# A change to a kernel

A Trainium2 kernel in raw Bass. Each change is traced through the code before it is run; then its result is given, and at the end why.

## The inputs

From the reference program:

~~~python
D_MODEL = 1024
BATCH = 1
SEQ = 512
DEPTH = 1
D_A = D_MODEL
K_A = 3
D_B = D_MODEL
K_B = 31
N_MEM = 256
N_HEADS = 4
HEAD_DIM = D_MODEL // N_HEADS
D_ATT = N_HEADS * HEAD_DIM
N_BRANCH = 3
D_FF = 2816
K_F = 3
EPS = 1e-6
IN_SPLITS = (3 * D_A, 3 * D_A + 2 * D_B, 3 * D_A + 2 * D_B + D_ATT)
D_IN = 3 * D_A + 2 * D_B + D_ATT + N_BRANCH * D_MODEL
N_MIXERS = 4
NEG = -1e30
BIG = 1e30
T5_BUCKETS = 32
T5_MAX_DIST = 128
ATTN_HEADS = 16
HEAD_DIM_2 = D_MODEL // ATTN_HEADS
KV_HEADS = 4
GQA = ATTN_HEADS // KV_HEADS
Q_BLOCK = 128
SWA_WINDOW = 128
RWKV_HEAD = 64
RWKV_HEADS = D_MODEL // RWKV_HEAD
RWKV_LORA_W = 64
RWKV_LORA_A = 64
RWKV_GN_EPS = 64e-5
NSA_CMP_LEN = 32
NSA_CMP_STRIDE = 16
NSA_CMP_HIDDEN = 128
NSA_SEL_LEN = 64
NSA_TOPK = 16
NSA_WINDOW = 512
NSA_SEL_QCHUNK = 64
LRU_WIDTH = 1280
LRU_BLOCKS = 16
LRU_BLOCK = LRU_WIDTH // LRU_BLOCKS
LRU_C = 8.0
CONV_WIDTH = 4
_drawn_inputs = setup_inputs
def setup_inputs(seed=0):
    out = dict(first_inputs(seed))
    for name, value in second_inputs(seed + 1).items():
        if name != "x":
            out[name + "_2"] = value
    return out
def setup_inputs(seed=0):
    import zlib
    import numpy as np
    out = dict(_drawn_inputs(seed))
    spreads = {}
    factors = {'norm_mix_g': 2.859,
     'norm_mem_g': 8.0,
     'b_gate': 8.0,
     'conv_b_bias': 4.177,
     'ln_b_g': 7.733,
     'ln_b_b': 8.0,
     'norm_ffn_g': 4.333,
     'norm_final_g': 2.913,
     'norm_g_2': 5.023,
     'a_sinks_2': 33.825}
    for name, (base, spread) in spreads.items():
        noise = np.random.default_rng([zlib.crc32(name.encode()), seed]).standard_normal(out[name].shape)
        drawn = base * np.exp(spread * noise) if base else spread * noise
        out[name] = __import__('jax').numpy.asarray(drawn.astype(out[name].dtype))
    for name, factor in factors.items():
        out[name] = (out[name] * factor).astype(out[name].dtype)
    return out
~~~

## The kernel

This version passes the check below. Parts that the changes do not touch are left out, as marked.

~~~python
from contextlib import ExitStack
import concourse.bass as bass
from concourse import mybir
F32 = mybir.dt.float32
F32R = mybir.dt.float32r
ALU = mybir.AluOpType
ACT = mybir.ActivationFunctionType
AX_X = mybir.AxisListType.X
P = 128
SEQ = 512
D = 1024
KT = D // P
MEM = 256
TAPS = 31
F_TILES = 22
HEADS_A, HEADS_B, KV_B = 4, 16, 4
WINDOW = 128
EPS = 1e-6
NEG = -1e30
UNIT = KT * P
SLOTS = 4
R_KV = 0
R_LONG = 4
R_Q = 8
R_SHORT = 10
R_MIX_A = 16
R_MIX_C = 20
R_MIX_B = 24
R_OUT = 28
R_UP = 30
R_DOWN = 41
R_QKV = 47
R_Z = 50
R_LAST = 52
ROUNDS = 54
DOWN_SKIPS = 4
X_TILES = (7, 8, 9, 10, 11, 12, 13, 14)
X_SQUARES = {1: (0, 1), 2: (2, 3), 3: (4, 5), 4: (6, 7)}
X_ROOT = 6
CONV_LONG = (5, 4)
CONV_Q = 5
CONV_SHORT = (6, 0, 2, 6, 0, 4)
CONV_A = 5
CONV_ENDS = 3
LN_MEAN = 4
LN_CENTRE = {5: (0, 1), 6: (2, 3), 7: (4, 5), 8: (6, 7)}
LN_TOTAL = 9
LN_ROOT = 10
LN_TILES = {11: (0, 1), 12: (2, 3), 13: (4, 5), 14: (6, 7)}
Z_BANK = 3
PARAMS = {}
# ... lines 52 to 57 left out
N_PARAMS = _at
N_MEM, N_X, N_LN, N_FFN, N_FINAL, N_LAST = range(6)
def build(nc, weights, x, mem, params, consts, table, onehot, out):
    with ExitStack() as ctx:
        base = 16512
        top = [0]
        def sb(name, shape, dt, kb=None):
            n = 4
            for v in shape[1:]:
                n *= v
            if kb is None:
                at = TEMPS + top[0]
                top[0] += (n + 31) // 32 * 32
            else:
                at = int(kb * 1024)
            return nc.alloc_sbuf_tensor_at(name, shape, dt, offset=base + at)
        TEMPS = 185 * 1024
        def sem(name):
            return ctx.enter_context(nc.semaphore(name))
# ... lines 77 to 89 left out
        ya_low = sb("ya_low", [P, KT, SEQ], F32R, 145)
        yb_high = sb("yb_high", [P, KT, SEQ], F32R, 129)
        yb_low = sb("yb_low", [P, KT, SEQ], F32R, 145)
        mem_in = sb("mem_in", [P, KT, MEM], F32, 161)
        k_mem = sb("k_mem", [P, KT, MEM], F32, 161)
        v_mem = sb("v_mem", [P, 2, D], F32, 169)
        merged = sb("merged", [P, KT, SEQ], F32, 161)
        m_high = sb("m_high", [P, KT, SEQ], F32R, 97)
        m_low = sb("m_low", [P, KT, SEQ], F32R, 113)
        x1 = sb("x1", [P, KT, SEQ], F32, 80)
        f_high = sb("f_high", [P, F_TILES, SEQ], F32R, 97)
        f_low = sb("f_low", [P, F_TILES, SEQ], F32R, 141)
        x2 = sb("x2", [P, KT, SEQ], F32, 48)
        bias = sb("bias", [P, HEADS_B, 2 * P], F32, 113)
        y_res = sb("y_res", [P, KT, SEQ], F32, 97)
        xn_high = sb("xn_high", [P, KT, SEQ], F32R, 80)
        xn_low = sb("xn_low", [P, KT, SEQ], F32R, 64)
        q2 = sb("q2", [P, KT, SEQ], F32, 129)
        k2 = sb("k2", [P, 2, SEQ], F32, 145)
        v2 = sb("v2", [P, 4, 2 * P], F32, 149)
        z = sb("z", [P, KT, SEQ], F32, 153)
        o2 = sb("o2", [P, KT, SEQ], F32, 48)
        o2_high = sb("o2_high", [P, KT, SEQ], F32R, 129)
        o2_low = sb("o2_low", [P, KT, SEQ], F32R, 48)
        x3 = sb("x3", [P, KT, SEQ], F32, 80)
# ... lines 115 to 127 left out
        square = sb("square", [P, 2, SEQ], F32)
# ... lines 129 to 131 left out
        small = sb("small", [P, 6, 4], F32)
# ... lines 133 to 141 left out
        ffn_y = [gate[:, 0, :], gate[:, 1, :], conv_acc, conv_sum]
# ... lines 143 to 149 left out
        ones, ident = ones_sb[:, :], ident_sb[:, :]
        def col(name, j):
            return par[:, bass.ds(j + PARAMS[name], 1)]
        acc = ctx.enter_context(nc.psum_tensor("acc", [P, SLOTS, SEQ], F32))
        side = ctx.enter_context(nc.psum_tensor("side", [P, 4, SEQ], F32))
        strip_dram = nc.dram_tensor("strip_dram", [HEADS_B, 3 * P], F32, kind="Internal")
        rows_dram = nc.dram_tensor("rows_dram", [P, HEADS_B * 3 * P], F32, kind="Internal")
# ... lines 157 to 159 left out
        unit_done = sem("unit_done")
        taken = [sem(f"result_taken{s}") for s in range(SLOTS)]
# ... lines 162 to 174 left out
        rstd_ready = sem("rstd_ready")
        scaled = sem("scaled")
        act_high = sem("act_high")
        act_low = sem("act_low")
# ... lines 179 to 204 left out
        ffn_first = sem("ffn_first")
# ... lines 206 to 213 left out
        strip_stored = sem("strip_stored")
        bias_landed = sem("bias_landed")
        gain2_done = sem("gain2_done")
        gained_cleared = sem("gained_cleared")
        gained_squared = sem("gained_squared")
        gained_added = sem("gained_added")
        gained_stat = sem("gained_stat")
        second_step = sem("second_step")
        root2_done = sem("root2_done")
        rstd2_ready = sem("rstd2_ready")
        rstd2_kept = sem("rstd2_kept")
        rstd_mem_kept = sem("rstd_mem_kept")
        y_ready = sem("y_ready")
        sw_scores = sem("sw_scores")
        sw_step = sem("sw_step")
        sw_minus = sem("sw_minus")
        sw_sum = sem("sw_sum")
        sw_recip = sem("sw_recip")
        sw_exp = sem("sw_exp")
        sw_ready = sem("sw_ready")
        sw_turned = sem("sw_turned")
        sw_turned_act = sem("sw_turned_act")
        sw_turned_dve = sem("sw_turned_dve")
        sw_pv = sem("sw_pv")
        sw_out = sem("sw_out")
# ... lines 239 to 244 left out
        def uses(m, s):
            if not isinstance(m, int) or m < R_QKV:
                return m
            if m < R_LAST:
                return m - DOWN_SKIPS
            return R_Z - DOWN_SKIPS + m - R_LAST + (KT if s == Z_BANK else 0)
        def stats(norm, n):
            return (slice(4, 4 + n), 2) if norm == N_MEM else (slice(0, n), 3)
        def at_least(eng, s, n):
            if not isinstance(n, int) or n > 0:
                eng.wait_ge(s, n)
        def older(step):
            return sum(1 for t in range(step) if t % 8 >= 2)
        GATE_EARLY = {10: 0, 11: 1, 12: 2, 13: 3}
        def take_window(act, it):
            p, n = it // 4, it % 4
            act.wait_ge(sw_pv, it + 1)
            act.activation(o2[:, 4 * p:4 * p + 4, n * P:(n + 1) * P],
                           acc[:, 2, :].rearrange("p (r c) -> p r c", r=4), ACT.Copy).then_inc(sw_out, 1)
        block = ctx.enter_context(nc.Block())
        @block.sync
# ... lines 266 to 310 left out
        def _(act):
            def round_high(m, s):
                if isinstance(m, int) and m >= ROUNDS:
                    return
                act.wait_ge(landed[s], 16 * m + 16)
                at_least(act, unit_done, 4 * m + (s - 3))
                act.activation(w_high[:, s, :], raw[s][:, :], ACT.Copy).then_inc(weight_high, 1)
            def ahead(m, s):
                round_high(m + (s + 2) // 4, (s + 2) % 4)
            def squares(norm, k, src, width, *waits):
                n = KT * norm + k
                for w in waits:
                    act.wait_ge(*w)
                at_least(act, square_added, n - 1)
                act.activation(square[:, k % 2, 0:width], src, ACT.Square).then_inc(squared, 1)
            def root(norm, n=SEQ // P):
                cols, _ = stats(norm, n)
                act.wait_ge(recip_done, norm + 1)
                act.activation(root_col[:, cols], stat_col[:, cols], ACT.Sqrt).then_inc(root_done, 1)
            def high_tiles(first, high, width):
                for k in range(KT):
                    act.wait_ge(scaled, first - KT + k + 1)
                    act.activation(high[:, k, :], part[:, k % 2, 0:width], ACT.Copy).then_inc(act_high, 1)
            def gate_of(m, half, bias_col=None):
                act.wait_ge(unit_done, 4 * m + (2 * half + 1))
                at_least(act, taken[2 * half + 1], m)
                act.activation(gate[:, half, :], acc[:, 2 * half, :], ACT.Sigmoid,
                               bias=0.0 if bias_col is None else bias_col).then_inc(taken[2 * half], 1)
            def x_high(k):
                act.wait_ge(scaled, k + 1)
                act.activation(h_high[:, k, :], part[:, k % 2, :], ACT.Copy).then_inc(act_high, 1)
# ... lines 342 to 382 left out
            def attend(head, stage):
# ... lines 384 to 390 left out
                if stage == 4:
                    act.wait_ge(probs_turned, head + 1)
                    at_least(act, pv_done, head)
                    act.activation(probs_t[:, 0, :], side[:, 2, :], ACT.Copy).then_inc(turned_act, 1)
                if stage == 0 and head:
                    head -= 1
# ... lines 397 to 400 left out
            def short_body(i):
                for e in range(12):
# ... lines 403 to 405 left out
                    if what == 0:
                        act.wait_ge(unit_done, 4 * m + (s + 1))
                        at_least(act, short_step, 4 * tile - 3)
                        if tile == 0:
                            act.wait_ge(taken[1], R_SHORT)
                        act.activation(short_c, acc[:, s, :], ACT.Copy).then_inc(taken[s], 1)
                    if what == 2:
                        act.wait_ge(short_step, 4 * tile + 4)
# ... lines 414 to 417 left out
            attend(HEADS_A, 0)
            def mix_round(m, first, branch, extra=None):
                for s in range(SLOTS):
                    ahead(m, s)
                    if s % 2 == 1:
                        gate_of(m, s // 2, col("gate_b", 2 * m + (s // 2 - 2 * first + KT * branch)))
                    if extra:
                        extra(m, s)
            def merge_high(m, s):
                if s % 2 == 1:
                    j = 2 * m + (s // 2 - 2 * R_MIX_B)
                    act.wait_ge(merge_done, j + (KT + 1))
                    act.activation(m_high[:, j, :], merged[:, j, :], ACT.Copy).then_inc(merged_high, 1)
            with act.Fori(R_MIX_A, R_MIX_C) as m:
                mix_round(m, R_MIX_A, 0)
            def ln_work(m, s):
# ... lines 434 to 437 left out
                if i == LN_ROOT:
                    root(N_LN)
                for k in LN_TILES.get(i, ()):
                    act.wait_ge(ln_scaled, k + 1)
                    act.activation(part[:, k % 2, :], part[:, k % 2, :], ACT.Silu, bias=col("ln_b", k),
                                   scale=col("ln_g", k)).then_inc(ln_silu, 1)
                    act.wait_ge(ln_silu, k + 1)
                    act.activation(yb_high[:, k, :], part[:, k % 2, :], ACT.Copy).then_inc(ln_high, 1)
            for m in range(R_MIX_C, R_MIX_B):
                mix_round(m, R_MIX_C, 2, ln_work)
            with act.Fori(R_MIX_B, R_OUT) as m:
                mix_round(m, R_MIX_B, 1, merge_high)
            def residual_round(m, first, norm, src):
                for s in range(SLOTS):
                    ahead(m, s)
                    n = 4 * m + (s - 4 * first)
                    act.wait_ge(taken[s], uses(first, s) + 1 + (m - first))
                    at_least(act, square_added, n + (KT * norm - 1))
                    act.activation(square[:, s % 2, :], src[:, n, :], ACT.Square).then_inc(squared, 1)
            with act.Fori(R_OUT, R_UP) as m:
                residual_round(m, R_OUT, N_FFN, x1)
            root(N_FFN)
            high_tiles(2 * KT, h_high, SEQ)
            def up_round(m):
                for s in range(SLOTS):
                    ahead(m, s)
                    half = s // 2
                    j = 2 * m + (half - 2 * R_UP)
                    w = 3 * j + (3 * F_TILES * (s % 2) + 2)
                    act.wait_ge(unit_done, 4 * m + (s + 1))
                    at_least(act, ffn_mul, 2 * m + (half - 2 * R_UP - 1))
                    act.activation(ffn_y[s], acc[:, s, :], ACT.Copy, scale=col("ffn_w", w)).then_inc(ffn_first, 1)
                    if s % 2 == 1:
                        act.wait_ge(taken[s - 1], m + 1)
                        act.activation(ffn_y[s - 1], ffn_y[s - 1], ACT.Silu).then_inc(ffn_silu, 1)
                        act.wait_ge(ffn_mul, j + 1)
                        act.activation(f_high[:, j, :], part[:, half, :], ACT.Copy).then_inc(ffn_high, 1)
            up_round(R_UP)
            with act.Fori(R_UP + 1, R_DOWN) as m:
                up_round(m)
            def down_body(i):
                for e in range(12):
                    m, s, n = 3 * i + (R_DOWN + e // 4), e % 4, 4 * i + e // 3
                    ahead(m, s)
                    if e % 3 == 2:
                        act.wait_ge(taken[e // 3], i + (R_DOWN + 1))
                        at_least(act, square_added, n + (KT * N_FINAL - 1))
                        act.activation(square[:, e // 3 % 2, :], x2[:, n, :], ACT.Square).then_inc(squared, 1)
                        at_least(act, gained_added, n - 1)
                        act.activation(gate[:, e // 3 % 2, :], x2[:, n, :], ACT.Square, scale=col("g_final", n))\
                           .then_inc(gained_squared, 1)
                        act.activation(xn_high[:, n, :], x2[:, n, :], ACT.Copy, scale=gain2[:, n:n + 1])\
                           .then_inc(act_high, 1)
# ... lines 491 to 501 left out
            act.wait_ge(root2_done, 1)
            act.wait_ge(unit_done, 4 * R_Z)
            for t in range(4):
                v = act.activation(v2[:, t, :], acc[:, 2 + t // 2, 2 * P * (t % 2):2 * P * (t % 2 + 1)], ACT.Copy,
# ... lines 506 to 508 left out
            def exps(step):
                lo = 0 if step % 8 >= 2 else P
                pr, sm = sw_probs[step % 3], sw_small[step % 3]
                act.wait_ge(sw_minus, step + 1)
                act.wait_ge(sw_step, 6 * step + 6)
                for r in range(4):
                    act.activation(pr[:, r, lo:], pr[:, r, lo:], ACT.Exp, bias=sm[:, 0, r:r + 1],
                                   accum_out=sm[:, 1, r:r + 1]).then_inc(sw_exp, 1)
                act.activation(sm[:, 2, :], sm[:, 2, :], ACT.Exp).then_inc(sw_exp, 1)
            def silus(tiles):
                for k in tiles:
                    act.wait_ge(taken[Z_BANK], uses(R_Z, 0) + k + 1)
                    act.activation(z[:, k, :], z[:, k, :], ACT.Silu).then_inc(z_silu, 1)
            for step in range(3):
                exps(step)
            for step in range(2 * KT):
# ... lines 525 to 527 left out
                at_least(act, sw_pv, (step - 3) // 2 + 1)
                act.activation(sw_probs_t[step % 3][:, 1, :], acc[:, 1, :], ACT.Copy).then_inc(sw_turned_act, 1)
                if step % 2 == 0 and step:
                    take_window(act, step // 2 - 1)
# ... lines 532 to 535 left out
                if step in GATE_EARLY:
                    k = GATE_EARLY[step]
                    act.wait_ge(gated, k + 1)
                    act.activation(o2_high[:, k, :], part[:, k % 2, :], ACT.Copy).then_inc(gated_high, 1)
            take_window(act, KT - 1)
            silus(range(4, KT))
            for k in range(4, KT):
                act.wait_ge(gated, k + 1)
                act.activation(o2_high[:, k, :], part[:, k % 2, :], ACT.Copy).then_inc(gated_high, 1)
            for m in range(R_LAST, ROUNDS):
                residual_round(m, R_LAST, N_LAST, x3)
            root(N_LAST)
        @block.tensor
        def _(pe):
            def product(m, s, moving, width=SEQ, blocks=range(KT), bank=None, first=True, last=True,
                        used=None, ready=None, skip=0, ends=True):
                bank = s if bank is None else bank
                pe.wait_ge(weight_low, 4 * m + (s + 1))
                if first:
                    at_least(pe, taken[bank], uses(m, bank) if used is None else used)
                for b, k in enumerate(blocks):
                    if ready:
                        pe.wait_ge(ready[0], ready[1] + k + 1)
                    for w, v in ((w_high, 0), (w_high, 1), (w_low, 0)):
                        mm = pe.matmul(acc[:, bank, 0:width], w[:, s, (skip + b) * P:(skip + b + 1) * P],
                                       moving[v][:, k, :], start=first and b == 0 and w is w_high and v == 0,
                                       stop=last and b == len(blocks) - 1 and w is w_low)
                if ends:
                    mm.then_inc(unit_done, 1)
            def two(m, s, moving, ready, width=SEQ):
                for i in range(2):
                    pe.wait_ge(weight_low, 4 * m + (s + i + 1))
                    at_least(pe, taken[s + i], uses(m, s + i))
                for k in range(KT):
                    pe.wait_ge(ready[0], ready[1] + k + 1)
                    for i in range(2):
                        for w, v in ((w_high, 0), (w_high, 1), (w_low, 0)):
                            mm = pe.matmul(acc[:, s + i, 0:width], w[:, s + i, k * P:(k + 1) * P],
                                           moving[v][:, k, :], start=k == 0 and w is w_high and v == 0,
                                           stop=k == KT - 1 and w is w_low)
                        if k == KT - 1:
                            mm.then_inc(unit_done, 1)
            def rows(m, s, still, tiles):
                pe.wait_ge(weight_low, 4 * m + (s + 2))
                for i in range(2):
                    at_least(pe, taken[s + i], uses(m, s + i))
                half = tiles // 2
                for t in range(tiles):
                    at = 2 * P * (t % half)
                    for k in range(KT):
                        for v, w in ((0, w_high), (0, w_low), (1, w_high)):
                            mm = pe.matmul(acc[:, s + t // half, at:at + 2 * P], still[v][:, k, t * P:(t + 1) * P],
                                           w[:, s:s + 2, k * P:(k + 1) * P], start=k == 0 and v == 0 and w is w_high,
                                           stop=k == KT - 1 and v == 1)
                mm.then_inc(unit_done, 2)
            def total(norm, width):
                pe.wait_ge(square_added, KT * (norm + 1))
                bank = stats(norm, 1)[1]
                sums = x_sum if norm == N_X else sum_sq
                for t in range(width // P):
                    mm = pe.matmul(side[:, bank, t:t + 1], sums[:, t * P:(t + 1) * P], ones[:, 0:1],
                                   start=True, stop=True)
                mm.then_inc(stat_done, 1)
            def spread(norm, width):
                pe.wait_ge(root_done, norm + 1)
                cols, bank = stats(norm, width // P)
                for t in range(width // P):
                    mm = pe.matmul(side[:, bank, t * P:(t + 1) * P], root_col[:, cols][:, t:t + 1].broadcast_to((P, P)), ident,
                                   start=True, stop=True)
                mm.then_inc(rstd_ready, 1)
            h = (h_high, h_low)
            memory = (mem_high, mem_low)
# ... lines 608 to 661 left out
            pe.wait_ge(short_low, KT)
            def mix_round(m, moving):
                for s in range(SLOTS):
                    product(m, s, h if s % 2 == 0 else moving)
# ... lines 666 to 668 left out
            for m in range(R_MIX_C, R_MIX_B):
                for s in range(SLOTS):
                    product(m, s, h if s % 2 == 0 else (o_high, o_low))
                    i = 4 * (m - R_MIX_C) + s
                    if i == LN_MEAN:
                        pe.wait_ge(conv_step, 32 * KT)
                        pe.matmul(side[:, 2, :], ones, conv_sum, start=True, stop=True).then_inc(mean_done, 1)
                    if i == LN_TOTAL:
                        total(N_LN, SEQ)
                    if i == LN_ROOT:
                        spread(N_LN, SEQ)
            product(R_MIX_B, 0, h)
            product(R_MIX_B, 1, (yb_high, yb_low), ready=(ln_low, 0))
            product(R_MIX_B, 2, h)
            product(R_MIX_B, 3, (yb_high, yb_low))
            with pe.Fori(R_MIX_B + 1, R_OUT) as m:
                mix_round(m, (yb_high, yb_low))
            two(R_OUT, 0, (m_high, m_low), (merged_low, 0))
            for s in range(2, SLOTS):
                product(R_OUT, s, (m_high, m_low))
            for s in range(SLOTS):
                product(R_OUT + 1, s, (m_high, m_low))
            total(N_FFN, SEQ)
            spread(N_FFN, SEQ)
            two(R_UP, 0, h, (act_low, 2 * KT))
            for s in range(2, SLOTS):
                product(R_UP, s, h)
            with pe.Fori(R_UP + 1, R_DOWN) as m:
                for s in range(SLOTS):
                    product(m, s, h)
            def down_body(i):
                for e in range(12):
                    m, s = 3 * i + (R_DOWN + e // 4), e % 4
                    blocks = (range(0, 8), range(8, 15), range(15, 22))[e % 3]
                    if e < 3:
                        pe.wait_ge(ffn_low, blocks[-1] + 1)
                    product(m, s, (f_high, f_low), blocks=blocks, bank=e // 3, first=e % 3 == 0,
                            last=e % 3 == 2, used=i + R_DOWN)
            down_body(0)
# ... lines 708 to 732 left out
            def window_of(step):
                g, n = 2 * (step // 8) + step % 2, step % 8 // 2
                return g, g // 2, 64 * (g % 2), n, (0, 1) if n else (1,)
            def scores(step):
                g, p, at, n, blocks = window_of(step)
                at_least(pe, sw_step, 6 * (step - 2) + 4)
                for r in range(4):
                    mm = pe.matmul(side[:, 2 * (step % 2) + r // 2, MEM * (r % 2) + P * blocks[0]:MEM * (r % 2) + MEM],
                                   q2[at:at + 64, 4 * p + r, n * P:(n + 1) * P],
                                   k2[at:at + 64, p, (n - 1 + blocks[0]) * P:(n + 1) * P], start=True, stop=True)
                mm.then_inc(sw_scores, 1)
            def turn(step):
                blocks = window_of(step)[4]
                pe.wait_ge(sw_ready, step + 1)
                at_least(pe, sw_turned_act, step)
                at_least(pe, sw_turned_dve, older(step))
                for b in blocks:
                    for r in range(4):
                        mm = pe.transpose(acc[:, b, r * P:(r + 1) * P], sw_probs[step % 3][:, r, b * P:(b + 1) * P],
                                          ident)
                mm.then_inc(sw_turned, 1)
            def outputs(it):
                step = 2 * it
                n, blocks = window_of(step)[3:]
                pe.wait_ge(sw_turned_act, step + 2)
                at_least(pe, sw_turned_dve, older(step + 2))
                at_least(pe, sw_out, it)
                for b in blocks:
                    for e in range(2):
                        g, _, at = window_of(step + e)[:3]
                        mm = pe.matmul(acc[at:at + 64, 2, :], v2[:, n - 1 + b, g * 64:(g + 1) * 64],
                                       sw_probs_t[(step + e) % 3][:, b, :], start=b == blocks[0], stop=b == 1)
                mm.then_inc(sw_pv, 1)
# ... lines 766 to 789 left out
        def _(dve):
            def take_low(m, s):
                if isinstance(m, int) and m >= ROUNDS:
                    return
                dve.wait_ge(weight_high, 4 * m + (s + 1))
                dve.tensor_tensor(w_low[:, s, :], raw[s][:, :], w_high[:, s, :].bitcast(F32), ALU.subtract)\
                   .then_inc(weight_low, 1)
            def ahead(m, s):
                take_low(m + (s + 2) // 4, (s + 2) % 4)
            def clear_sum(n):
                dve.memset(sum_sq[:, :], 0.0).then_inc(sum_cleared, 1)
            def add_square(norm, k, slot, width=SEQ):
                n = k + KT * norm
                dve.wait_ge(squared, n + 1)
                at_least(dve, square_added, n)
                dve.wait_ge(sum_cleared, norm + 1)
                dve.tensor_tensor(sum_sq[:, 0:width], sum_sq[:, 0:width], square[:, slot, 0:width], ALU.add)\
                   .then_inc(square_added, 1)
            def mean_square(norm, width):
                n = width // P
                cols, bank = stats(norm, n)
                dve.wait_ge(stat_done, norm + 1)
                dve.tensor_scalar(stat_col[:, cols], side[:, bank, 0:n], 1.0 / D, EPS, ALU.mult, ALU.add)\
                   .then_inc(stat_read, 1)
                dve.wait_ge(stat_read, norm + 1)
                dve.reciprocal(stat_col[:, cols], stat_col[:, cols]).then_inc(recip_done, 1)
                clear_sum(norm + 1)
            def scale_tile(first, k, src, gain, width):
                dve.scalar_tensor_tensor(part[:, k % 2, 0:width], src, col(gain, k), side[:, 3, 0:width],
                                         ALU.mult, ALU.mult).then_inc(scaled, 1)
            def low_tile(first, k, high, low, width):
                dve.wait_ge(act_high, first + k + 1)
                dve.tensor_tensor(low[:, k, :], part[:, k % 2, 0:width], high[:, k, :].bitcast(F32), ALU.subtract)\
                   .then_inc(act_low, 1)
            def scale_all(norm, first, src, gain, high, low, width):
                dve.wait_ge(rstd_ready, norm + 1)
                for k in range(KT):
                    at_least(dve, act_low, first + k - 1)
                    scale_tile(first, k, src[:, k, :], gain, width)
                    if k:
                        low_tile(first, k - 1, high, low, width)
                low_tile(first, KT - 1, high, low, width)
# ... lines 832 to 893 left out
            def conv_by(n, at=[0]):
                for _ in range(n):
                    conv(at[0] // steps, [at[0] % steps])
                    at[0] += 1
# ... lines 898 to 936 left out
            def short_body(i):
                for e in range(12):
# ... lines 939 to 958 left out
                    if what == 2:
# ... lines 960 to 966 left out
                        dve.tensor_tensor(ya_low[:, tile, :], part[:, t % 2, :], ya_high[:, tile, :].bitcast(F32),
                                          ALU.subtract).then_inc(short_low, 1)
            for i in range(2):
                short_body(i)
            attend(HEADS_A, 0)
            def mix_round(m, first, kind, extra=None):
                for s in range(SLOTS):
                    ahead(m, s)
                    if s % 2 == 1:
                        half = s // 2
                        j = 2 * m + (half - 2 * first)
                        dve.wait_ge(taken[s - 1], m + 1)
                        dve.wait_ge(unit_done, 4 * m + (s + 1))
                        if kind == 0:
                            dve.tensor_tensor(merged[:, j, :], acc[:, s, :], gate[:, half, :], ALU.mult)\
                               .then_inc(taken[s], 1)
                        else:
                            dve.tensor_tensor(gate[:, half, :], acc[:, s, :], gate[:, half, :], ALU.mult)\
                               .then_inc(merge_part, 1)
                            dve.wait_ge(merge_part, j + (KT * (kind - 1) + 1))
                            dve.tensor_tensor(merged[:, j, :], merged[:, j, :], gate[:, half, :], ALU.add)\
                               .then_inc(merge_done, 1)
                            dve.wait_ge(merge_done, j + (KT * (kind - 1) + 1))
                            dve.memset(small[:, 5, 0:1], 0.0).then_inc(taken[s], 1)
                    if extra:
                        extra(m, s)
            def conv_part(m, s):
                conv_by(CONV_A)
            for m in range(R_MIX_A, R_MIX_C):
                mix_round(m, R_MIX_A, 0, conv_part)
            def ln_work(m, s):
# ... lines 998 to 1001 left out
                if i == LN_MEAN:
                    dve.wait_ge(mean_done, 1)
                    dve.tensor_scalar(mean, side[:, 2, :], 1.0 / D, None, ALU.mult).then_inc(mean_read, 1)
                    dve.wait_ge(mean_read, 1)
                if i in LN_CENTRE:
                    for k in LN_CENTRE[i]:
                        dve.tensor_tensor(long_u[:, k, 1:SEQ + 1], long_u[:, k, 1:SEQ + 1], mean,
                                          ALU.subtract).then_inc(centred, 1)
                    for k in LN_CENTRE[i]:
                        add_square(N_LN, k, k % 2)
                if i == LN_ROOT:
                    mean_square(N_LN, SEQ)
                if i == LN_ROOT + 1:
                    dve.wait_ge(rstd_ready, N_LN + 1)
                for k in LN_TILES.get(i, ()):
                    at_least(dve, ln_low, k - 1)
                    dve.tensor_tensor(part[:, k % 2, :], long_u[:, k, 1:SEQ + 1], side[:, 3, :], ALU.mult)\
                       .then_inc(ln_scaled, 1)
                for k in LN_TILES.get(i, ()):
                    dve.wait_ge(ln_high, k + 1)
                    dve.tensor_tensor(yb_low[:, k, :], part[:, k % 2, :], yb_high[:, k, :].bitcast(F32),
                                      ALU.subtract).then_inc(ln_low, 1)
            for m in range(R_MIX_C, R_MIX_B):
                mix_round(m, R_MIX_C, 1, ln_work)
            def merge_low(m, s):
                if s % 2 == 1:
                    j = 2 * m + (s // 2 - 2 * R_MIX_B)
                    dve.wait_ge(merged_high, j + 1)
                    dve.tensor_tensor(m_low[:, j, :], merged[:, j, :], m_high[:, j, :].bitcast(F32), ALU.subtract)\
                       .then_inc(merged_low, 1)
            with dve.Fori(R_MIX_B, R_OUT) as m:
                mix_round(m, R_MIX_B, 2, merge_low)
            dve.wait_ge(x_again, 16)
            def residual_round(m, first, norm, dst, src):
                for s in range(SLOTS):
                    ahead(m, s)
                    n = 4 * m + (s - 4 * first)
                    dve.wait_ge(unit_done, 4 * m + (s + 1))
                    dve.tensor_tensor(dst[:, n, :], acc[:, s, :], src[:, n, :], ALU.add).then_inc(taken[s], 1)
                    add_square(norm, n, s % 2)
            with dve.Fori(R_OUT, R_UP) as m:
                residual_round(m, R_OUT, N_FFN, x1, x1)
            mean_square(N_FFN, SEQ)
            scale_all(N_FFN, 2 * KT, x1, "g_ffn", h_high, h_low, SEQ)
            def up_round(m):
                for s in range(SLOTS):
                    ahead(m, s)
                    half = s // 2
                    j = 2 * m + (half - 2 * R_UP)
                    w = 3 * j + 3 * F_TILES * (s % 2)
                    dve.wait_ge(ffn_first, 4 * m + (s + 1 - 4 * R_UP))
                    y = ffn_y[s]
                    dve.scalar_tensor_tensor(y[:, 1:SEQ], acc[:, s, 0:SEQ - 1], col("ffn_w", w + 1), y[:, 1:SEQ],
                                             ALU.mult, ALU.add).then_inc(ffn_step, 1)
                    dve.wait_ge(ffn_step, 4 * m + (s + 1 - 4 * R_UP))
                    dve.scalar_tensor_tensor(y[:, 2:SEQ], acc[:, s, 0:SEQ - 2], col("ffn_w", w), y[:, 2:SEQ],
                                             ALU.mult, ALU.add).then_inc(taken[s], 1)
                    if s % 2 == 1:
                        dve.wait_ge(taken[s], m + 1)
                        dve.wait_ge(ffn_silu, j + 1)
                        at_least(dve, ffn_low, j - 1)
                        dve.tensor_tensor(part[:, half, :], ffn_y[s - 1], y, ALU.mult).then_inc(ffn_mul, 1)
                        dve.wait_ge(ffn_high, j + 1)
                        dve.tensor_tensor(f_low[:, j, :], part[:, half, :], f_high[:, j, :].bitcast(F32),
                                          ALU.subtract).then_inc(ffn_low, 1)
            up_round(R_UP)
            with dve.Fori(R_UP + 1, R_DOWN) as m:
                up_round(m)
            def down_body(i):
                for e in range(12):
                    m, s, n = 3 * i + (R_DOWN + e // 4), e % 4, 4 * i + e // 3
                    ahead(m, s)
                    if e % 3 == 2:
                        dve.wait_ge(unit_done, 4 * m + (s + 1))
                        dve.tensor_tensor(x2[:, n, :], acc[:, e // 3, :], x1[:, n, :], ALU.add)\
                           .then_inc(taken[e // 3], 1)
                        add_square(N_FINAL, n, e // 3 % 2)
                        dve.wait_ge(gained_squared, n + 1)
                        at_least(dve, gained_added, n)
                        dve.tensor_tensor(sum_gained, sum_gained, gate[:, e // 3 % 2, :], ALU.add)\
                           .then_inc(gained_added, 1)
                        dve.wait_ge(act_high, 3 * KT + n + 1)
                        dve.scalar_tensor_tensor(xn_low[:, n, :], x2[:, n, :], gain2[:, n:n + 1],
                                                 xn_high[:, n, :].bitcast(F32), ALU.mult, ALU.subtract)\
                           .then_inc(act_low, 1)
            dve.wait_ge(ffn_mul, F_TILES)
            dve.memset(sum_gained, 0.0).then_inc(gained_cleared, 1)
# ... lines 1089 to 1093 left out
            dve.wait_ge(strip_done, 1)
            dve.tensor_tensor(strip, side[0:HEADS_B, 2, 0:3 * P], neg_sb, ALU.add).then_inc(strip_ready, 1)
            down_body(1)
            def root_times(k):
                dve.wait_ge(unit_done, 4 * R_QKV + k + 1)
                dst, scale = (q2[:, k, :], 1.0 / 8) if k < KT else (k2[:, k - KT, :], 1.0)
                dve.scalar_tensor_tensor(dst, acc[:, k % 4, :], scale, rstd2, ALU.mult, ALU.mult)\
                   .then_inc(taken[k % 4], 1)
# ... lines 1102 to 1108 left out
            dve.scalar_tensor_tensor(stat_col[:, 4:8], stat_col[:, 0:4], EPS * D, side[:, 2, 0:4],
                                     ALU.mult, ALU.add).then_inc(second_step, 1)
            dve.wait_ge(second_step, 1)
            dve.reciprocal(stat_col[:, 4:8], stat_col[:, 4:8]).then_inc(second_step, 1)
            dve.reciprocal(stat_col[:, 0:4], stat_col[:, 0:4]).then_inc(recip_done, 1)
            clear_sum(N_FINAL + 1)
            for m in range(R_QKV, R_Z):
                for s in range(SLOTS):
# ... lines 1117 to 1119 left out
                    if k == 2:
                        dve.wait_ge(rstd2_ready, 1)
                        dve.tensor_copy(rstd2, side[:, 2, :]).then_inc(rstd2_kept, 1)
                        dve.wait_ge(rstd2_kept, 1)
                        for j in range(2):
                            root_times(j)
                        dve.wait_ge(rstd_ready, N_FINAL + 1)
                    if 2 <= k < KT + 2:
                        root_times(k)
                        dve.scalar_tensor_tensor(y_res[:, k - 2, :], x2[:, k - 2, :], col("g_final", k - 2),
                                                 side[:, 3, :], ALU.mult, ALU.mult).then_inc(y_ready, 1)
            dve.wait_ge(bias_landed, 16)
            def biased(step):
# ... lines 1133 to 1148 left out
            def normalised(step):
                lo = 0 if step % 8 >= 2 else P
                pr, sm = sw_probs[step % 3], sw_small[step % 3]
                dve.wait_ge(sw_exp, 5 * step + 5)
                dve.tensor_tensor(sm[:, 4, :], sm[:, 1, :], sm[:, 2, :], ALU.add).then_inc(sw_sum, 1)
                dve.wait_ge(sw_sum, step + 1)
                dve.reciprocal(sm[:, 4, :], sm[:, 4, :]).then_inc(sw_recip, 1)
                dve.wait_ge(sw_recip, step + 1)
                dve.tensor_tensor(pr[:, :, lo:], pr[:, :, lo:],
                                  sm[:, 4, :].unsqueeze(2).broadcast_to((P, 4, 2 * P - lo)), ALU.mult)\
                   .then_inc(sw_ready, 1)
            def gate_tile(k):
                dve.wait_ge(z_silu, k + 1)
                dve.wait_ge(sw_out, 4 * (k // 4) + 4)
                at_least(dve, gated_low, k - 1)
                dve.tensor_tensor(part[:, k % 2, :], o2[:, k, :], z[:, k, :], ALU.mult).then_inc(gated, 1)
            def gated_low_of(k):
                dve.wait_ge(gated_high, k + 1)
                dve.tensor_tensor(o2_low[:, k, :], part[:, k % 2, :], o2_high[:, k, :].bitcast(F32), ALU.subtract)\
                   .then_inc(gated_low, 1)
            def gate_result(j):
                dve.wait_ge(unit_done, 4 * R_Z + j + 1)
                dve.tensor_tensor(z[:, j, :], acc[:, Z_BANK, :], rstd2, ALU.mult).then_inc(taken[Z_BANK], 1)
# ... lines 1172 to 1218 left out
def kernel(**inputs):
# ... lines 1220 to 1223 left out
    def units(w):
        n = w.shape[1] // P
        return w.reshape(KT, P, n, P).transpose(2, 1, 0, 3).reshape(n, P, UNIT)
    def pairs(u, v):
        return np.stack([u, v], 1).reshape(-1, P, UNIT)
# ... lines 1229 to 1249 left out
    def channels(t):
        return np.ascontiguousarray(t.reshape(-1, KT, P).transpose(2, 1, 0))
    def cols(t):
        t = np.atleast_2d(t)
        return t.reshape(t.shape[0], -1, P).transpose(2, 1, 0).reshape(P, -1)
# ... lines 1255 to 1270 left out
    args = [nc.dram_tensor(n, v.shape, mybir.dt.from_np(v.dtype), kind="ExternalInput").ap()
            for n, v in arrays.items()]
    out = nc.dram_tensor("out", (P, KT, SEQ), F32, kind="ExternalOutput").ap()
# ... lines 1274 to 1278 left out
~~~

## The check

Each version is built for the chip and then run in the instruction-level simulator with its race detector on. The run must end, and the outputs must be finite and agree with the reference within bounds. A version can fail by a data race, a semaphore race, a deadlock, NaN or inf, wrong values, a read of memory that it has not written, or a refusal by the build. The simulator fills memory that was never written with NaN and refuses most reads of bytes that still belong to an earlier tile.

## Change 1, to the kernel above

~~~diff
--- before.py
+++ after.py
@@ -99,6 +99,9 @@
         x1 = sb("x1", [P, KT, SEQ], F32, 80)
         f_high = sb("f_high", [P, F_TILES, SEQ], F32R, 97)
         f_low = sb("f_low", [P, F_TILES, SEQ], F32R, 141)
+        xg_high = sb("xg_high", [P, KT, SEQ], F32R, 145)
+        xg_low = sb("xg_low", [P, KT, SEQ], F32R, 161)
+        rstd_ffn = sb("rstd_ffn", [P, SEQ], F32, 177)
         x2 = sb("x2", [P, KT, SEQ], F32, 48)
         bias = sb("bias", [P, HEADS_B, 2 * P], F32, 113)
         y_res = sb("y_res", [P, KT, SEQ], F32, 97)
@@ -223,6 +226,11 @@
         rstd2_ready = sem("rstd2_ready")
         rstd2_kept = sem("rstd2_kept")
         rstd_mem_kept = sem("rstd_mem_kept")
+        rstd_ffn_kept = sem("rstd_ffn_kept")
+        gained_high = sem("gained_high")
+        gained_low = sem("gained_low")
+        first_scaled = sem("first_scaled")
+        first_conv = sem("first_conv")
         y_ready = sem("y_ready")
         sw_scores = sem("sw_scores")
         sw_step = sem("sw_step")
@@ -447,32 +455,48 @@
                 mix_round(m, R_MIX_C, 2, ln_work)
             with act.Fori(R_MIX_B, R_OUT) as m:
                 mix_round(m, R_MIX_B, 1, merge_high)
-            def residual_round(m, first, norm, src):
+            def residual_round(m, first, norm, src, gained=False):
                 for s in range(SLOTS):
                     ahead(m, s)
                     n = 4 * m + (s - 4 * first)
                     act.wait_ge(taken[s], uses(first, s) + 1 + (m - first))
                     at_least(act, square_added, n + (KT * norm - 1))
                     act.activation(square[:, s % 2, :], src[:, n, :], ACT.Square).then_inc(squared, 1)
+                    if gained:
+                        act.activation(xg_high[:, n, :], src[:, n, :], ACT.Copy, scale=col("g_ffn", n))\
+                           .then_inc(gained_high, 1)
             with act.Fori(R_OUT, R_UP) as m:
-                residual_round(m, R_OUT, N_FFN, x1)
+                residual_round(m, R_OUT, N_FFN, x1, True)
+            for s in range(2):
+                ahead(R_UP, s)
             root(N_FFN)
             high_tiles(2 * KT, h_high, SEQ)
-            def up_round(m):
-                for s in range(SLOTS):
-                    ahead(m, s)
+            def up_round(m, opening=False):
+                for s in range(SLOTS):
+                    first_pair = opening and s < 2
+                    if first_pair:
+                        ahead(m, s + 2)
+                    elif not opening:
+                        ahead(m, s)
                     half = s // 2
                     j = 2 * m + (half - 2 * R_UP)
                     w = 3 * j + (3 * F_TILES * (s % 2) + 2)
-                    act.wait_ge(unit_done, 4 * m + (s + 1))
+                    if first_pair:
+                        act.wait_ge(first_scaled, s + 1)
+                    else:
+                        act.wait_ge(unit_done, 4 * m + (s + 1))
                     at_least(act, ffn_mul, 2 * m + (half - 2 * R_UP - 1))
-                    act.activation(ffn_y[s], acc[:, s, :], ACT.Copy, scale=col("ffn_w", w)).then_inc(ffn_first, 1)
+                    act.activation(ffn_y[s], square[:, s, :] if first_pair else acc[:, s, :], ACT.Copy,
+                                   scale=col("ffn_w", w)).then_inc(ffn_first, 1)
                     if s % 2 == 1:
-                        act.wait_ge(taken[s - 1], m + 1)
+                        if first_pair:
+                            act.wait_ge(first_conv, 1)
+                        else:
+                            act.wait_ge(taken[s - 1], m + 1)
                         act.activation(ffn_y[s - 1], ffn_y[s - 1], ACT.Silu).then_inc(ffn_silu, 1)
                         act.wait_ge(ffn_mul, j + 1)
                         act.activation(f_high[:, j, :], part[:, half, :], ACT.Copy).then_inc(ffn_high, 1)
-            up_round(R_UP)
+            up_round(R_UP, True)
             with act.Fori(R_UP + 1, R_DOWN) as m:
                 up_round(m)
             def down_body(i):
@@ -562,11 +586,13 @@
                                        stop=last and b == len(blocks) - 1 and w is w_low)
                 if ends:
                     mm.then_inc(unit_done, 1)
-            def two(m, s, moving, ready, width=SEQ):
+            def two(m, s, moving, ready, width=SEQ, between={}):
                 for i in range(2):
                     pe.wait_ge(weight_low, 4 * m + (s + i + 1))
                     at_least(pe, taken[s + i], uses(m, s + i))
                 for k in range(KT):
+                    if k in between:
+                        between[k]()
                     pe.wait_ge(ready[0], ready[1] + k + 1)
                     for i in range(2):
                         for w, v in ((w_high, 0), (w_high, 1), (w_low, 0)):
@@ -688,11 +714,9 @@
                 product(R_OUT, s, (m_high, m_low))
             for s in range(SLOTS):
                 product(R_OUT + 1, s, (m_high, m_low))
-            total(N_FFN, SEQ)
-            spread(N_FFN, SEQ)
-            two(R_UP, 0, h, (act_low, 2 * KT))
-            for s in range(2, SLOTS):
-                product(R_UP, s, h)
+            two(R_UP, 0, (xg_high, xg_low), (gained_low, 0),
+                between={2: lambda: total(N_FFN, SEQ), 5: lambda: spread(N_FFN, SEQ)})
+            two(R_UP, 2, h, (act_low, 2 * KT))
             with pe.Fori(R_UP + 1, R_DOWN) as m:
                 for s in range(SLOTS):
                     product(m, s, h)
@@ -1032,39 +1056,63 @@
             with dve.Fori(R_MIX_B, R_OUT) as m:
                 mix_round(m, R_MIX_B, 2, merge_low)
             dve.wait_ge(x_again, 16)
-            def residual_round(m, first, norm, dst, src):
+            def residual_round(m, first, norm, dst, src, gained=False):
                 for s in range(SLOTS):
                     ahead(m, s)
                     n = 4 * m + (s - 4 * first)
                     dve.wait_ge(unit_done, 4 * m + (s + 1))
                     dve.tensor_tensor(dst[:, n, :], acc[:, s, :], src[:, n, :], ALU.add).then_inc(taken[s], 1)
                     add_square(norm, n, s % 2)
+                    if gained:
+                        dve.wait_ge(gained_high, n + 1)
+                        dve.scalar_tensor_tensor(xg_low[:, n, :], dst[:, n, :], col("g_ffn", n),
+                                                 xg_high[:, n, :].bitcast(F32), ALU.mult, ALU.subtract)\
+                           .then_inc(gained_low, 1)
             with dve.Fori(R_OUT, R_UP) as m:
-                residual_round(m, R_OUT, N_FFN, x1, x1)
+                residual_round(m, R_OUT, N_FFN, x1, x1, True)
+            for s in range(2):
+                ahead(R_UP, s)
             mean_square(N_FFN, SEQ)
+            dve.wait_ge(rstd_ready, N_FFN + 1)
+            dve.tensor_copy(rstd_ffn[:, :], side[:, 3, :]).then_inc(rstd_ffn_kept, 1)
             scale_all(N_FFN, 2 * KT, x1, "g_ffn", h_high, h_low, SEQ)
-            def up_round(m):
-                for s in range(SLOTS):
-                    ahead(m, s)
+            def up_round(m, opening=False):
+                if opening:
+                    dve.wait_ge(rstd_ffn_kept, 1)
+                    for s in range(2):
+                        ahead(m, s + 2)
+                        dve.wait_ge(unit_done, 4 * m + s + 1)
+                        dve.tensor_tensor(square[:, s, :], acc[:, s, :], rstd_ffn[:, :], ALU.mult)\
+                           .then_inc(first_scaled, 1)
+                        dve.wait_ge(first_scaled, s + 1)
+                        dve.memset(small[:, 5, 0:1], 0.0).then_inc(taken[s], 1)
+                for s in range(SLOTS):
+                    if not opening:
+                        ahead(m, s)
+                    first_pair = opening and s < 2
+                    u = square[:, s, :] if first_pair else acc[:, s, :]
                     half = s // 2
                     j = 2 * m + (half - 2 * R_UP)
                     w = 3 * j + 3 * F_TILES * (s % 2)
                     dve.wait_ge(ffn_first, 4 * m + (s + 1 - 4 * R_UP))
                     y = ffn_y[s]
-                    dve.scalar_tensor_tensor(y[:, 1:SEQ], acc[:, s, 0:SEQ - 1], col("ffn_w", w + 1), y[:, 1:SEQ],
+                    dve.scalar_tensor_tensor(y[:, 1:SEQ], u[:, 0:SEQ - 1], col("ffn_w", w + 1), y[:, 1:SEQ],
                                              ALU.mult, ALU.add).then_inc(ffn_step, 1)
                     dve.wait_ge(ffn_step, 4 * m + (s + 1 - 4 * R_UP))
-                    dve.scalar_tensor_tensor(y[:, 2:SEQ], acc[:, s, 0:SEQ - 2], col("ffn_w", w), y[:, 2:SEQ],
-                                             ALU.mult, ALU.add).then_inc(taken[s], 1)
+                    dve.scalar_tensor_tensor(y[:, 2:SEQ], u[:, 0:SEQ - 2], col("ffn_w", w), y[:, 2:SEQ],
+                                             ALU.mult, ALU.add).then_inc(first_conv if first_pair else taken[s], 1)
                     if s % 2 == 1:
-                        dve.wait_ge(taken[s], m + 1)
+                        if first_pair:
+                            dve.wait_ge(first_conv, 2)
+                        else:
+                            dve.wait_ge(taken[s], m + 1)
                         dve.wait_ge(ffn_silu, j + 1)
                         at_least(dve, ffn_low, j - 1)
                         dve.tensor_tensor(part[:, half, :], ffn_y[s - 1], y, ALU.mult).then_inc(ffn_mul, 1)
                         dve.wait_ge(ffn_high, j + 1)
                         dve.tensor_tensor(f_low[:, j, :], part[:, half, :], f_high[:, j, :].bitcast(F32),
                                           ALU.subtract).then_inc(ffn_low, 1)
-            up_round(R_UP)
+            up_round(R_UP, True)
             with dve.Fori(R_UP + 1, R_DOWN) as m:
                 up_round(m)
             def down_body(i):
~~~

### Trace

1. The hunks, in order.
- SBUF: `xg_high` [P,8,512] at 145 KiB, `xg_low` at 161 KiB, `rstd_ffn` [P,512] at 177 KiB.
- New semaphores: `rstd_ffn_kept`, `gained_high`, `gained_low`, `first_scaled`, `first_conv`.
- ACT: `residual_round` writes `xg_high`; `ahead` calls of round 30 move; the opening `up_round` reads `square` for s=0,1.
- PE: `two` gains `between`; round 30 runs `xg` into `acc` banks 0,1 with `total` at k=2 and `spread` at k=5, then `h` into banks 2,3.
- DVE: writes `xg_low`, copies `side[:, 3, :]` to `rstd_ffn`, scales banks 0,1 into `square`, increments `taken[0..1]` by a memset.

2. Address ranges. A [P,8,512] fp32 tile is 16 KiB: `xg_high` 145-161, `xg_low` 161-177, `rstd_ffn` 177-179, below TEMPS at 185. `xg_high` overlays `yb_low`, `xg_low` overlays `merged`, and all three lie inside `f_low` (141-185, 2 KiB per j). `f_low` j=0,1 are 141-145, j=2 starts at 145, j=18 is 177-179. The allocations in lines 77-89 and 115-127 are left out.

3. Is `yb_low` dead before `xg_high` is written? PE last reads it in round 27. ACT writes tile n after `taken[s]` ≥ 29+(m−28), which DVE raises after `unit_done` ≥ 4m+s+1 ≥ 113. The Trainium skill, "PSUM — Partial Sum Buffer", states that matmuls start and complete in program order, so the round-27 reads have finished. That same `taken` wait covers ACT's read of `x1[:, n, :]`.

4. Is `merged` dead before `xg_low` is written? The first write, n=0, follows `unit_done` ≥ 113, raised in `two(R_OUT, 0, ...)` at k=7 after `merged_low` ≥ 8. `merge_low` j=7 waited `merged_high` ≥ 8, so all ACT and DVE reads of `merged` were complete. The write itself waits `gained_high` ≥ n+1, and ACT raised that after `taken[s]`, which covers the same-engine read of `dst`.

5. Does `f_low` overwrite live data? j=2 is written in round 31 after `ffn_high` ≥ 3, behind ACT's `unit_done` ≥ 126; the `xg` reads ended at `unit_done` 122. j=18 is written in round 39, long after DVE waited `first_scaled` ≥ 2 on the last reader of `rstd_ffn`. PE reads `f_low` only after `ffn_low` waits, under its own name, fully rewritten.

6. Weight order. `ahead(m, s)` rounds unit 4m+s+2. Round 29 ends with units (30,0),(30,1) = 120,121. The new loop `ahead(30,0..1)` gives 122,123; the opening `ahead(30,2..3)` gives 124,125; s=2,3 of the opening call none; round 31 starts with (31,2) = 126. Both ACT and DVE keep sequence 120..126, so `weight_high` and `weight_low` counts still mean the same units. Waits on ACT: unit 122 needs `unit_done` ≥ 119, 123 needs 120, 124 needs 121, 125 needs 122.

7. Deadlock before the norm? Units 119 and 120 end round 29 and need only weights already made. PE `two(30,0)` waits `weight_low` 121,122, `taken[0..1]` ≥ 30 (raised in round 29) and `gained_low` ≥ k+1, all raised in rounds 28-29. At k=2 `total` waits `square_added` ≥ 32; DVE's last add is n=7+24, giving 32. DVE does `take_low` 122,123, then `mean_square` waits `stat_done` ≥ 4. ACT `root` waits `recip_done` ≥ 4. At k=5 `spread` waits `root_done` ≥ 4. PE then ends k=7 with `unit_done` 121,122. No wait in this chain points back.

8. Deadlock after it? `scale_all` and `high_tiles` interleave as before and give `act_low` 17..24, which `two(30,2)` consumes; its `weight_low` 123,124 and `taken[2..3]` ≥ 30 are already met. DVE opening s=0: `take_low(31,0)` needs `weight_high` ≥ 125; ACT makes it after `high_tiles`, needing `unit_done` 121, met. DVE raises `first_scaled` 1. ACT s=0 copies; `ffn_mul` wait is −1, skipped. DVE s=1 needs `weight_high` ≥ 126, made at ACT s=1 with `unit_done` 122. ACT then waits `first_scaled` 2, copies, waits `first_conv` 1, which DVE raises in its s=0 convolution after `ffn_first` 1. Silu, `ffn_mul` 1, `ffn_high` 1 follow. The SP loads are left out; the order of `weight_low` they could depend on is unchanged.

9. PSUM. `total` and `spread` write `side` bank 3, a different tensor and bank from `acc` 0,1, so their `start=True` leaves the open groups' written-bits alone. DVE's read in `mean_square` precedes `spread` through `recip_done` and `root_done`. The copy to `rstd_ffn` waits `rstd_ready` ≥ 4; ACT does not touch `side` then. The next PE write of bank 3 comes after the down rounds. In the opening, banks 0,1 are read by DVE only, after `unit_done` 121,122, with one PSUM input. `taken[s]` reaches 31 by the memset issued after `first_scaled` ≥ s+1, so PE round 31 writes the bank only after the read completed. Each `taken[s]` still rises once in round 30.

10. `square` reuse. ACT's last writes (n=6,7) were consumed by adds at `square_added` 32, which reaches DVE through `stat_done` ≥ 4. DVE then writes both slots, ACT reads after `first_scaled`, DVE's convolution reads after `ffn_first`. The next ACT write, in `down_body`, waits `taken[0]` ≥ 42, raised far behind the `first_conv` ≥ 2 wait. `first_conv` ≥ 1 on ACT could be met by which increment? The s=0 one completes first: the s=1 steps sit behind `ffn_step` waits on the same queue, and the Trainium skill, same page, gives VectorE's queue as strict FIFO.

11. The memset on `small[:, 5, 0:1]`. Two memsets are separated by a `first_scaled` wait on an instruction between them, the pattern `mix_round` has with `merge_done`. The earlier one (round 27, s=3) raised `taken[3]` = 28, which PE waited on before `unit_done` 116, seen by DVE. Between the two new ones: the first raises `taken[0]`, and DVE waits only on later instructions' semaphores (`first_scaled` 2). This is a same-engine write-after-write of 0.0; the later instruction's completion on a FIFO queue orders it. How the detector treats it the Trainium skill does not say.

12. `ffn_y[0..1]` are `gate` halves. ACT's write now follows `first_scaled`; DVE's last uses ended at `merge_done` in round 27. Ordered.

13. Values and operands. Layout is channel on partition, token on free axis. W^T(x1·g)·rstd[token] equals W^T(x1·g·rstd), since `side[:, 3, :]` holds rstd per column on every partition. High plus low: ACT rounds x1·g to F32R, DVE subtracts it from the same fp32 product, the form of `xn_high`/`xn_low`. `col("g_ffn", n)` uses `bass.ds` with a loop value, as `col("ffn_w", w)` does as a Copy scale in `Fori`; n runs 0..7. `n + 1` waits work as register expressions. Five more semaphores is small against the 256 on the core, of which some are reserved.

14. Weighing. No cycle, no unwritten read and no numeric change was found. The riskiest new access is the write of `xg_low` over `merged`, closed by `dve.wait_ge(unit_done, 4 * m + (s + 1))` behind `merged_low` ≥ 8; next is the memset pair of step 11, and unseen tensors near 177 KiB. The forecast is a pass.

Verdict before the run: it passes the check (chance of passing: 82 in 100).

### Result

The version passed the check.

## Why change 1 passed

A near version deadlocked:

~~~text
DeadlockException: Deadlock detected!
simulate(): machine quiescent with 20 timeline(s) still parked — deadlock:
  core 0 I-1110: parked on SemWait { wait: SyncWait { sync_type: semaphore, id: 180, ant_name: Some("first_scaled"), wait_mode: sem_ge_imm, wait_value: Some(1), wait_reg: None }, receive_overhead_ns: 8 }
  core 0 I-218: parked on SemWait { wait: SyncWait { sync_type: semaphore, id: 161, ant_name: Some("ffn_low"), wait_mode: sem_ge_imm, wait_value: Some(22), wait_reg: None }, receive_overhead_ns: 8 }
[cut]
~~~

From that version to this one:

~~~diff
--- before.py
+++ after.py
@@ -475,5 +475,7 @@
                 for s in range(SLOTS):
                     first_pair = opening and s < 2
-                    if not first_pair:
+                    if first_pair:
+                        ahead(m, s + 2)
+                    elif not opening:
                         ahead(m, s)
                     half = s // 2
~~~

It holds because every weight unit is still prepared once, in order, on both ACT and DVE, and before anything that depends on it is waited for. The rule comes from the code: `weight_high` and `weight_low` are counts, so a wait names a unit only by its place in the sequence.

In the opening round DVE runs `ahead(m, s + 2)`, that is `take_low(31, 0)`, which waits `weight_high` ≥ 125 before the multiply that raises `first_scaled`. ACT's round 29 leaves `weight_high` at 122 and the loop `ahead(R_UP, s)` brings it to 124. The line `if first_pair: ahead(m, s + 2)` raises it to 125 before `act.wait_ge(first_scaled, s + 1)`, and needs `unit_done` ≥ 121, which does not depend on `first_scaled`.

The near version had `if not first_pair: ahead(m, s)`, which postpones unit 124 to s=2. ACT then waits `first_scaled` ≥ 1 with `weight_high` at 124, while DVE waits for 125: a cycle. The message shows I-1110 parked on `first_scaled` with value 1, which in the printed code can only be ACT's wait at s=0, since DVE's wait of that value follows its own increment. I-218 on `ffn_low` 22 is likely a downstream waiter. The simulator's pass settles nothing about the chip; no chip run is shown.

The trace in hindsight. Steps 6 and 8 decided it: units 120 to 126 in sequence, and `weight_high` ≥ 125 produced before ACT waits on `first_scaled`. One claim is false. Step 7 says "Units 119 and 120 end round 29"; in the numbering of step 6 round 29 ends with units 118 and 119, and 119 and 120 are the `unit_done` counts they raise. Step 11 stands: `product(28, 3)` waits `taken[3]` ≥ 28, and the two new memsets rest on queue order and a wait on an instruction between them, as in `mix_round`. The pass settles that the detector accepts that pair, and that unseen tensors near 177 KiB and the left-out SP loads (steps 2, 8) caused no failure in the simulator.

To carry over. When a change moves prefetch calls that raise a counting semaphore, list the count on both engines at each new cross-engine wait, and check that the producer raises the needed count before it blocks on the consumer.
